# A change to a kernel

A Trainium2 kernel in Tile. Each change is traced through the code before it is run; then its result is given, and at the end why.

## The inputs

From the reference program:

~~~python
D_MODEL = 1024
BATCH = 1
SEQ = 512
DEPTH = 2
CHUNK = 64
HEAD_DIM = 64
N_MIX_HEADS = D_MODEL // HEAD_DIM
MEM_HEADS = 4
SELF_HEADS = N_MIX_HEADS - MEM_HEADS
SWA_KV_HEADS = 3
SWA_GROUP = SELF_HEADS // SWA_KV_HEADS
WINDOW = 128
WINDOW_CHUNKS = WINDOW // CHUNK
ROT_DIM = HEAD_DIM // 4
ROT_HALF = ROT_DIM // 2
ROPE_THETA = 500000.0
FOX_BLOCK = 128
MEM_LEN = 256
D_FF = ((8 * D_MODEL // 3 + 127) // 128) * 128
N_EXPERTS = 8
TOP_K = 2
EXPERT_BLOCK = 128
LN_EPS = 1e-5
NEG = -1e30
ATTN_SCALE = HEAD_DIM ** -0.5
DN_ALPHA = (2.0 * DEPTH) ** 0.25
DN_BETA = (8.0 * DEPTH) ** -0.25
N_SWA_LAYERS = (DEPTH + 1) // 2
N_FOX_LAYERS = DEPTH // 2
SWA_IN = (SELF_HEADS + 2 * SWA_KV_HEADS + MEM_HEADS) * HEAD_DIM
FOX_IN = (3 * SELF_HEADS + MEM_HEADS) * HEAD_DIM + SELF_HEADS
kernel_name = "hybrid_swa_fox_memxattn_deepnorm_moe"
_drawn_inputs = setup_inputs
def setup_inputs(seed: int = 0) -> dict:
    key = jax.random.key(seed)
    ks = jax.random.split(key, 20)
    nrm = jax.random.normal
    f32 = jnp.float32
    x = nrm(ks[0], (BATCH, SEQ, D_MODEL), f32)
    mem = nrm(ks[1], (BATCH, MEM_LEN, D_MODEL), f32)
    offset = jax.random.randint(ks[2], (BATCH, 1), 0, 1 << 16, dtype=jnp.int32)
    positions = offset + jnp.arange(SEQ, dtype=jnp.int32)[None, :]
    sd = D_MODEL ** -0.5
    sf = D_FF ** -0.5
    return {
        "x": x,
        "mem": mem,
        "positions": positions,
        "w_in_swa": nrm(ks[3], (N_SWA_LAYERS, D_MODEL, SWA_IN), f32) * sd,
        "attn_sinks": nrm(ks[4], (N_SWA_LAYERS, SELF_HEADS), f32) * 0.5,
        "w_in_fox": nrm(ks[5], (N_FOX_LAYERS, D_MODEL, FOX_IN), f32) * sd,
        "b_forget": jax.random.uniform(ks[6], (N_FOX_LAYERS, SELF_HEADS), f32, 1.0, 4.0),
        "w_mem_kv": nrm(ks[7], (DEPTH, D_MODEL, 2 * MEM_HEADS * HEAD_DIM), f32) * sd,
        "w_out": nrm(ks[8], (DEPTH, D_MODEL, D_MODEL), f32) * sd * DN_BETA,
        "ln_attn_g": 1.0 + 0.02 * nrm(ks[9], (DEPTH, D_MODEL), f32),
        "ln_attn_b": 0.02 * nrm(ks[10], (DEPTH, D_MODEL), f32),
        "w_ffn_in": nrm(ks[11], (N_SWA_LAYERS, D_MODEL, 2 * D_FF), f32) * sd,
        "w_ffn_out": nrm(ks[12], (N_SWA_LAYERS, D_FF, D_MODEL), f32) * sf * DN_BETA,
        "w_router": nrm(ks[13], (N_FOX_LAYERS, D_MODEL, N_EXPERTS), f32) * sd,
        "b_router": 0.01 * nrm(ks[14], (N_FOX_LAYERS, N_EXPERTS), f32),
        "w_exp_in": nrm(ks[15], (N_FOX_LAYERS, N_EXPERTS, D_MODEL, 2 * D_FF), f32) * sd,
        "w_exp_out": nrm(ks[16], (N_FOX_LAYERS, N_EXPERTS, D_FF, D_MODEL), f32) * sf * DN_BETA,
        "ln_ffn_g": 1.0 + 0.02 * nrm(ks[17], (DEPTH, D_MODEL), f32),
        "ln_ffn_b": 0.02 * nrm(ks[18], (DEPTH, D_MODEL), f32),
    }
def setup_inputs(seed=0):
    import zlib
    import numpy as np
    out = dict(_drawn_inputs(seed))
    spreads = {}
    factors = {'attn_sinks': 39.954, 'b_router': 3.446}
    for name, (base, spread) in spreads.items():
        noise = np.random.default_rng([zlib.crc32(name.encode()), seed]).standard_normal(out[name].shape)
        drawn = base * np.exp(spread * noise) if base else spread * noise
        out[name] = __import__('jax').numpy.asarray(drawn.astype(out[name].dtype))
    for name, factor in factors.items():
        out[name] = (out[name] * factor).astype(out[name].dtype)
    return out
~~~

## The kernel

This version passes the check below. Parts that the changes do not touch are left out, as marked.

~~~python
import math
from contextlib import ExitStack
import concourse.bass as bass
import concourse.tile as tile
from concourse import mybir
from concourse._compat import with_exitstack
FT = mybir.dt.float32
BF = mybir.dt.bfloat16
FH = mybir.dt.float16
I32 = mybir.dt.int32
AF = mybir.ActivationFunctionType
OP = mybir.AluOpType
AX = mybir.AxisListType
PSUM = bass.MemoryType.PSUM
D = 1024
S = 512
NT = S // 128
KD = D // 128
FF = 2816
KF = FF // 128
HD = 64
NH = 12
MH = 4
ML = 256
NEXP = 8
ALPHA = 4.0 ** 0.25
EPS = 1e-5
NEG = -1e30
INV_FREQ = [1.0, 0.1939227432012558, 0.03760603070259094, 0.007292664609849453,
            0.0014142135623842478, 0.00027424818836152554, 5.3182957344688475e-05, 1.0313385246263351e-05]
TWO_PI = 2.0 * math.pi
C1 = 6.28125
C2 = 1015.0 / 524288.0
C3 = TWO_PI - C1 - C2
PI_F = 3.1415925
MAGIC = 12582912.0
SW = 256.0
SX = 4.0
SM = 16.0
SA = 16.0
SQ = 8.0
SV = 8.0
SP = 4096.0
SG = 32768.0
DS = 1.0 / (SX * SW)
CS = HD ** -0.5 / (SQ * SQ)
CHUNK = 2096
PIECE = 1048
CAP = [156, 128, 148, 130, 140, 136, 168, 128]
TURN = [0, 6, 2, 5, 3, 4, 1, 7]
NDEEP = 4
LAST = NEXP - 1
CMAX = max(CAP)
FAR = 4096.0
NRAW = 3
PN = 2
KEEP = 1
PRE = 4
LDV = 2
NQK = 3
ORDS, ORDX = "WFSOTMLN", "wFSTMNLO"
SWAF = "k0+20 k1+21 k2+22 k3+23 00 10 01 11 02 12 - 03 13 - o o o o o"
FOXC = "vv vv q k hh h h - hh h h - hh h h - h h h h h h h h - - o o o oo -"
# ... lines 64 to 69 stand in the diff
GROUPS = ((0, 1024), (1024, 1024), (2048, 768))
class Weights:
    only = 0
    def __init__(self, nc, raw, hl):
        self.nc, self.raw, self.hl = nc, raw, hl
        self.first, self.chunks = [0], []
        self.dma, self.cut, self.hcut, self.hpos = 0, 0, 0, 0
        self.wait = []
        self.done = 0
        self.deep, self.more = None, 0
        self.from_ = 1 << 30
        self.piece = PIECE
        self.shut = True
    def widen(self, pool, n):
        self.deep, self.more = pool, n
    def add(self, *parts):
        for src, n in parts:
            assert n <= CHUNK
            self.chunks.append([src, n, None, None])
        self.first.append(len(self.chunks))
        return len(self.first) - 2
    def load(self):
        while self.dma < len(self.chunks):
            i = self.dma - self.from_
            if i >= 0 and self.shut:
                return
            pool, back = self.raw, NRAW
            if i >= NRAW:
                if self.deep is None:
                    return
                ring = NRAW + self.more
                pool = self.raw if i % ring < NRAW else self.deep
                back = ring
            if self.dma >= self.cut + back:
                return
            c = self.chunks[self.dma]
            t = c[2] = pool.tile([128, CHUNK], FT, name="raw", bufs=NRAW if pool is self.raw else self.more)
            src = c[0]() if callable(c[0]) else c[0]
            self.nc.sync.dma_start(split_like(t[:, :c[1]], src), src)
            self.dma += 1
            if self.only == self.dma:
                return
    def load_n(self, n):
        self.only = self.dma + n
        self.load()
        self.only = 0
    def upper(self, force):
        if self.hcut >= len(self.chunks):
            return False
        c = self.chunks[self.hcut]
        if c[3] is None:
            if self.hcut - NHL >= self.done:
                assert not force
                return False
            c[3] = [self.hl.tile([128, CHUNK], FH, name=n) for n in ("wh", "wl")]
        if c[2] is None:
            self.load()
            if c[2] is None:
                assert not force
                return False
        t, (h, l) = c[2], c[3]
        p, e = self.hpos, min(self.hpos + self.piece, c[1])
        self.nc.scalar.activation(h[:, p:e], t[:, p:e], AF.Copy, scale=SW)
        self.wait.append((t[:, p:e], h[:, p:e], l[:, p:e], e == c[1]))
        self.hpos = e
        if e == c[1]:
            self.hcut, self.hpos = self.hcut + 1, 0
        return True
    def lower(self):
        src, h, l, end = self.wait.pop(0)
        self.nc.vector.scalar_tensor_tensor(l, src, SW, h, op0=OP.mult, op1=OP.subtract)
        if end:
            self.cut += 1
            self.load()
    def tick(self, n=1, force=False):
        for _ in range(n):
            new = self.upper(force)
            if self.wait and (len(self.wait) > LAG or not new):
                self.lower()
    def need(self, i):
# ... lines 150 to 182 left out
def trunk_kernel(ctx, tc, x, mem, positions, w_in_swa, attn_sinks, w_in_fox, b_forget, w_mem_kv, w_out,
# ... lines 184 to 187 left out
    rawp = ctx.enter_context(tc.tile_pool(name="rawp", bufs=NRAW))
# ... lines 189 to 193 left out
    ps = ctx.enter_context(tc.tile_pool(name="ps", bufs=1, space=PSUM))
    ctx.enter_context(tc.manual_schedule())
    def bank(name="A"):
        return ps.tile([128, 512], FT, name="bk", tag="A", bufs=4)
    def bank2():
        return ps.tile([128, 2, 512], FT, name="bk2", tag="S", bufs=2)
# ... lines 200 to 210 left out
    W = Weights(nc, rawp, hlp)
# ... lines 212 to 256 left out
    W.from_ = len(W.chunks)
# ... lines 258 to 260 left out
    for s in range(NEXP):
        u_ei.append([add_exp(s, 0, *[((k, k + 2), (c, c + n)) for k in range(0, KD, 2)])
                     for c0, n in GROUPS for c in (c0, FF + c0)])
        if s < LAST:
# ... lines 265 to 321 left out
        R["before"] = base.tile([128, 128], BF, name="before")
        nc.vector.tensor_scalar(R["before"], jp, 0.0, None, op0=OP.is_gt)
# ... lines 324 to 334 left out
    def transposed(src, dst, t, before=lambda q: None):
# ... lines 336 to 453 left out
    def att_trans(it):
# ... lines 455 to 459 left out
        for j0 in range(0, nh * nkb, 4):
            n = min(4, nh * nkb - j0)
            b = bank().rearrange("p (k n) -> p k n", n=128)
            for j in range(n):
                hh, kb = divmod(j0 + j, nkb)
                nc.tensor.transpose(b[:, j, :], it["P"][:, hh, kb * 128:(kb + 1) * 128], identf)
            o = (slice(None), slice(j0, j0 + n))
# ... lines 467 to 486 left out
    class Att:
# ... lines 488 to 491 left out
        def step(self, it=None, fill=()):
# ... lines 493 to 506 left out
            if b:
                todo["T"] = lambda: lows.extend(att_trans(b))
# ... lines 509 to 647 left out
    W.piece = 512
# ... lines 649 to 662 left out
    W.piece = PIECE
# ... lines 664 to 1007 left out
    crow, room, full, spare, turn, first, before, ones, wr, br = [
        R[n] for n in ("crow", "room", "full", "spare", "turn", "first", "before", "ones", "wr", "br")]
# ... lines 1010 to 1047 left out
    def turn1(t):
        pT[t] = op.tile([128, 2, KD, 128], FH, name="P", bufs=3)
        transposed(xtok[:, t, :], (pT[t][:, 0], pT[t][:, 1]), 0, lambda q: pair(t, q))
# ... lines 1051 to 1064 left out
        W.shut = False
# ... lines 1066 to 1070 left out
                                 start=i == 0, stop=i == t)
        c = slice(t0, t1)
        cross(posm[:, c], posm[:, c],
              pb[:, 32 + t0 * NEXP:32 + t1 * NEXP].rearrange("p (t e) -> p t e", e=NEXP), OP.add)
    def first_list(t0, t1):
        n = t1 - t0
        own = small.tile([128, NT, NEXP], FT, name="own")[:, :n]
        cross(own, posm[:, t0:t1], oh0[:, None, :].to_broadcast([128, n, NEXP]), OP.mult)
        nc.vector.tensor_reduce(pos0[:, t0:t1], own, axis=AX.X, op=OP.add)
        for t in range(t0, t1):
            nc.vector.tensor_scalar(oh_[0][:, t, :CAP[0]], iota_c[:, :CAP[0]], pos0[:, t:t + 1], None, op0=OP.is_equal)
    C0 = CAP[0]
    CM = min(C0, 128)
    xe_out = []
    def choose(js, ts):
        for j in js:
            i, k = divmod(j, KD)
            for t in ts:
                v = rows_of(i, t)[:, k // 4, k % 4 * 128:k % 4 * 128 + 128]
                o = xe_out[i][:, k // 4, k % 4 * CM:k % 4 * CM + CM]
                nc.tensor.matmul(o, v, oh_[0][:, t, :CM], start=k % 4 == 0 and t == 0, stop=t == NT - 1,
                                 skip_group_check=True)
                if C0 > CM:
                    o = xe_out[2][:, j * (C0 - CM):(j + 1) * (C0 - CM)]
                    nc.tensor.matmul(o, v, oh_[0][:, t, CM:C0], start=j == 0 and t == 0, stop=t == NT - 1,
                                     skip_group_check=True)
    def chosen_to(XA, i, parts, f):
        for q in parts:
            if q < 2:
                o, v = XA[i][:, 4 * q:4 * q + 4, :CM], xe_out[i][:, q, :4 * CM]
            elif C0 > CM:
                n = KD * (C0 - CM)
                o, v = XA[i][:, :, CM:C0], xe_out[2][:, i * n:i * n + n]
            else:
                continue
            f(o, v.rearrange("p (k c) -> p k c", k=o.shape[1]))
    oh_ = []
    def aside(t, h, k):
        if (t, h, k) == (2, 0, 3):
            route(0)
        if (t, h, k) == (3, 0, 3):
            route(1)
            ranks(0, 2, *rank_tmp())
        if (t, h, k) == (3, 0, 5):
            turn1(2)
        if (t, h, k) == (3, 1, 3):
            route(2)
            ranks(2, 3, *rank_tmp())
        if (t, h, k) == (3, 1, 11):
            oh_.append(op.tile([128, NT, CMAX], FH, name="PTh", bufs=2))
            pb3 = bank()
            choice(pb3)
            places_of(0, 3, pb3)
        if (t, h, k) == (3, 1, 15):
            xe_out.extend([bank2(), bank2(), bank()])
    def fox_all():
        yield from mem_items(Qm, KM1, VM1, op, 6)
        for p in range(4):
            yield from fox_items(p)
        for pair in zip(fox_items(4), fox_items(5)):
            yield from pair
        yield from (None,) * 3
    def fox_fills(n):
        for ch in n:
            if ch == "v":
                yield v_fill(vs.pop(0))
            if ch == "h":
                p, h, w = order.pop(0)
                yield qk_fill(p, w, 256 * h, 256 * h + 256)
            if ch in "qk":
                for h in range(2):
                    order.remove((0, h, int(ch == "k")))
                yield qk_fill(0, int(ch == "k"))
            if ch == "o":
                yield lambda: out_half(u_o1, mixT, gb1, *out_left.pop(0), turn1, aside)
    out_left = [(t, h) for t in range(NT) for h in range(2)]
    gb1 = ln_load(op, ln_attn_g[1], ln_attn_b[1])
    order = [(p, h, w) for p in range(4) for h in range(2) for w in (1, 0)]
    order += [(p, h, w) for h in range(2) for p in (4, 5) for w in (1, 0)]
    for it, n in zip(fox_all(), FOXC.split(), strict=True):
# ... lines 1151 to 1164 stand in the diff
    for i in range(NT):
        nc.tensor.matmul(pb[:, 64:64 + NEXP], ones, selb[:, i, :], start=i == 0, stop=i == NT - 1)
    choose(range(2 * KD), [NT - 1])
    fo.close()
    mix1.close()
    cx.close()
    deepx, dp = phase("rawd")
    W.widen(dp, NDEEP)
    W.load_n(PRE)
    mex, me = phase("moe")
    def small_t(name, shape, dt=FT):
        return me.tile(shape, dt, name=name)
    g4 = small_t("g4", V4)
    posS = small_t("posS", V3)
    XE = {}
    def blocks(s):
        return [(r, min(128, CAP[s] - r)) for r in range(0, CAP[s], 128)]
    def places(pool, col, c):
        oh = pool.tile([128, NT, CMAX], FH, name="oh", bufs=2)
        for t in range(NT):
            nc.vector.tensor_scalar(oh[:, t, :c], iota_c[:, :c], col(t), None, op0=OP.is_equal)
        return oh
    def fetch(pool, oh, n, rows_too=True):
        b = bank()
        idx = pool.tile([128, 2], I32, name="idx", bufs=2)
        to = pool.tile([128, 2], I32, name="to", bufs=2)
        rows = []
        for r, m in n:
            i = r // 128
            for t in range(NT):
                nc.tensor.matmul(b[:m, 2 * i:2 * i + 2], oh[:, t, r:r + m], tid[:, t, :], start=t == 0,
                                 stop=t == NT - 1)
        for r, m in n:
            i = r // 128
            if not rows_too:
                break
            nc.vector.tensor_copy(idx[:m, i:i + 1], b[:m, 2 * i:2 * i + 1])
            g = pool.tile([128, D], FT, name=f"xg{i}")
            nc.gpsimd.indirect_dma_start(out=g[:m, :], out_offset=None, in_=x2d,
                                         in_offset=bass.IndirectOffsetOnAxis(ap=idx[:m, i:i + 1], axis=0))
            rows.append(g)
        sums_at(pool, b, n, to)
        return rows, b, idx, to
    def sums_at(pool, b, n, to):
        w = pool.tile([128, 2], FT, name="tow", bufs=2)
        for r, m in n:
            i = r // 128
            nc.vector.scalar_tensor_tensor(w[:m, i:i + 1], b[:m, 2 * i + 1:2 * i + 2], 1.0, spare[:m, i:i + 1],
                                           op0=OP.subtract, op1=OP.mult)
            nc.vector.tensor_add(to[:m, i:i + 1], w[:m, i:i + 1], b[:m, 2 * i:2 * i + 1])
    def add_rows(y, to, i, m):
        nc.gpsimd.indirect_dma_start(out=total, out_offset=bass.IndirectOffsetOnAxis(ap=to[:m, i:i + 1], axis=0),
                                     in_=y[:m, :], in_offset=None, compute_op=OP.add)
    def flip(rows, n, xe):
        for (r, m), g in zip(n, rows):
            for q in range(2):
                b = bank().rearrange("p (k n) -> p k n", n=128)
                for k in range(4):
                    nc.tensor.transpose(b[:, k, :m], g[:m, (4 * q + k) * 128:(4 * q + k + 1) * 128],
                                        identf[:m, :m])
                o = (slice(None), slice(4 * q, 4 * q + 4), slice(r, r + m))
                high(xe[0][o], b[:, :, :m], SX)
                low(xe[1][o], b[:, :, :m], SX, xe[0][o])
    def gate_pair(pool, C, w, xe, act, i, tick, nj=2):
        wh, wl = w
        b = bank2()
        for jj in range(nj):
            f = slice(jj * 128, jj * 128 + 128)
            for s in range(2):
                for k in range(KD):
                    mm3(b[:, jj, s * C:s * C + C], wh[:, s, k, f], wl[:, s, k, f], xe[0][:, k, :C], xe[1][:, k, :C],
                        k == 0, k == KD - 1)
                tick()
        b = b[:, :nj]
        sa = pool.tile([128, 4, CMAX], FT, name="sa", bufs=nj)[:, :nj]
        j = slice(nj * i, nj * i + nj)
        def first():
            nc.scalar.activation(sa[:, :, :C], b[:, :, :C], AF.Silu, scale=DS)
        def second():
            nc.vector.scalar_tensor_tensor(sa[:, :, :C], b[:, :, C:2 * C], DS * SA, sa[:, :, :C], op0=OP.mult,
                                           op1=OP.mult)
        def third():
            high(act[0][:, j, :C], sa[:, :, :C])
        def fourth():
            low(act[1][:, j, :C], sa[:, :, :C], 1.0, act[0][:, j, :C])
        return first, second, third, fourth
    def down_group(C, w, act, acc, k0, kn, tick):
        wh, wl = w
        for d in range(4):
            f = slice(d * 128, d * 128 + 128)
            o = acc[d // 2][:, (d % 2) * C:(d % 2) * C + C]
            for k in range(kn):
                kk = k0 + k
                first = kk == 0 and d % 2 == 0
                lastk = kk == KF - 1
                nc.tensor.matmul(o, wh[:, k, f], act[0][:, kk, :C], start=first, stop=False, skip_group_check=True)
                nc.tensor.matmul(o, wh[:, k, f], act[1][:, kk, :C], start=False, stop=False, skip_group_check=True)
                nc.tensor.matmul(o, wl[:, k, f], act[0][:, kk, :C], start=False, stop=lastk, skip_group_check=True)
            tick()
    def blocks_of(C, u, n, c0, nb, xe, b, tick, passes=(0, 1, 2)):
        for kk in range(0, KD, 2):
            a = W.first[u] + kk // 2
            wh = W.need_high(a) if 2 not in passes else W.need(a)[0]
            wl = None if 2 not in passes else W.need(a)[1]
            for f in range(nb):
                o = b[:, f // 2, (f % 2) * C:(f % 2) * C + C]
                for k in (kk, kk + 1):
                    c = (k - kk) * n + c0 + f * 128
                    for p in passes:
                        w = (wl if p == 2 else wh)[:, c:c + 128]
                        nc.tensor.matmul(o, w, xe[p == 1][:, k, :C], start=p == 0 and k == 0 and f % 2 == 0,
                                         stop=p == 2 and k == KD - 1, skip_group_check=True)
            if nb == 4 or kk % 4:
                tick()
            if c0 + nb * 128 == n and 2 in passes:
                W.free(u, kk // 2 + 1)
    def quad(C, b, up, sa, act, j0, nb):
        v = b[:, :nb // 2, :2 * C].rearrange("p a (f c) -> p a f c", c=C)
        sv = sa[:, :nb, :C].rearrange("p (a f) c -> p a f c", f=2)
        j = slice(j0, j0 + nb)
        if not up:
            return [lambda: nc.scalar.activation(sv, v, AF.Silu, scale=DS)]
        return [lambda: nc.vector.scalar_tensor_tensor(sv, v, DS * SA, sv, op0=OP.mult, op1=OP.mult),
                lambda: high(act[0][:, j, :C], sa[:, :nb, :C]),
                lambda: nc.gpsimd.tensor_sub(act[1][:, j, :C], sa[:, :nb, :C], act[0][:, j, :C])]
    def down_wide(C, u, act, acc, k0, kn, tick):
        wh, wl = unit(u, D)
        for j in range(0, kn, 2):
            for d in range(KD):
                c = slice(d * 128, d * 128 + 128)
                o = acc[d // 2][:, (d % 2) * C:(d % 2) * C + C]
                for k in (j, j + 1):
                    kk = k0 + k
                    first = kk == 0 and d % 2 == 0
                    nc.tensor.matmul(o, wh[:, k, c], act[0][:, kk, :C], start=first, stop=False, skip_group_check=True)
                    nc.tensor.matmul(o, wh[:, k, c], act[1][:, kk, :C], start=False, stop=False, skip_group_check=True)
                    nc.tensor.matmul(o, wl[:, k, c], act[0][:, kk, :C], start=False, stop=kk == KF - 1,
                                     skip_group_check=True)
                if d % 4 == 3:
                    tick()
            if j + 2 < kn:
                W.free(u, j // 2 + 1)
    def rows_out(s, C, acc, g, to):
        yt = mx.tile([128, KD, CMAX], FT, name="yt")
        def lift(q):
            nc.scalar.activation(yt[:, 2 * q:2 * q + 2, :C], acc[q][:, :2 * C].rearrange("p (d c) -> p d c", c=C),
                                 AF.Copy, scale=1.0 / (SA * SW * SG))
        def turn_back(r, m, h, yr):
            i, c = r // 128, slice(512 * h, 512 * h + 512)
            b = bank()
            for d in range(4):
                nc.tensor.transpose(b[:m, d * 128:(d + 1) * 128], yt[:, 4 * h + d, r:r + m], identf)
            nc.scalar.activation(yr[:m, c], b[:m, :], AF.Identity, scale=g[:m, i:i + 1])
            if s == LAST - 1:
# ... lines 1319 to 1325 stand in the diff
        return steps
    def join(x, m, c, b, g, st):
        nc.vector.scalar_tensor_tensor(x[:m, c], b[:m, :], g, x[:m, c], op0=OP.mult, op1=OP.add)
        nc.vector.bn_stats(st, x[:m, c])
    def down_direct(C, w, act, acc, k0, kn, tick, cols=((0, 512),), between=None):
        wh, wl = w
        for c0, c1 in cols:
            o, c = (acc[0][:C, c0:c1] if len(acc) == 1 else acc[c0 // 256][:C, :256]), slice(c0, c1)
            for k in range(kn):
                kk = k0 + k
                a, b = act[0][:, kk, :C], act[1][:, kk, :C]
                nc.tensor.matmul(o, a, wh[:, k, c], start=kk == 0, stop=False, skip_group_check=True)
                nc.tensor.matmul(o, a, wl[:, k, c], start=False, stop=False, skip_group_check=True)
                nc.tensor.matmul(o, b, wh[:, k, c], start=False, stop=kk == KF - 1, skip_group_check=True)
                if k % 2:
                    tick()
            if between:
                between(c0, c1)
    def down_rows(pool, C, n, acc, put):
        yt = pool.tile([128, 4, CMAX], FT, name="yt")
        for q in range(2):
            nc.scalar.activation(yt[:, 2 * q:2 * q + 2, :C],
                                 acc[q][:, :2 * C].rearrange("p (d c) -> p d c", c=C), AF.Copy, scale=1.0 / (SA * SW))
        def later():
            for r, m in n:
                b = bank()
                for d in range(4):
                    nc.tensor.transpose(b[:m, d * 128:(d + 1) * 128], yt[:, d, r:r + m], identf)
                put(r, m, b)
        return later
    V2 = [128, NEXP, NEXP]
    a2, b2, c2 = small_t("a2", V2), small_t("b2", V2), small_t("c2", V2)
    cnt, key, slot, cntS, nits, cum8 = [small_t(n, [128, NEXP]) for n in ("cnt", "key", "slot", "cntS", "nits", "cum8")]
    ose = small_t("ose", V2)
    more = small_t("more", [128, NEXP, NT])
    toti = small_t("toti", [128, 1], I32)
    def look(o, m, v, tmp):
        cross(tmp, m, v[:, None, :].to_broadcast(V2), OP.mult)
        nc.vector.tensor_reduce(o, tmp, axis=AX.X, op=OP.add)
    top = small_t("top", [128, NEXP])
    over = small_t("over", [128, NEXP, NT])
    tot = small_t("tot", [128, 1])
    def beyond():
        nc.vector.max(out=top, in_=key)
        cross(over, top[:, :, None].to_broadcast([128, NEXP, NT]), full, OP.is_gt)
        nc.vector.tensor_reduce(tot, over.rearrange("p a b -> p (a b)"), axis=AX.X, op=OP.add)
        nc.vector.tensor_copy(toti, tot)
    def order_of():
        nc.vector.scalar_tensor_tensor(key, oh0, FAR * NEXP, first, op0=OP.mult, op1=OP.add)
        nc.vector.scalar_tensor_tensor(key, pb[:, 64:64 + NEXP], float(NEXP), key, op0=OP.mult, op1=OP.add)
        nc.vector.tensor_copy(cnt, pb[:, 64:64 + NEXP])
        cross(a2, key[:, None, :].to_broadcast(V2), key[:, :, None].to_broadcast(V2), OP.is_gt)
        nc.vector.tensor_reduce(slot, a2, axis=AX.X, op=OP.add)
        cross(ose, slot[:, None, :].to_broadcast(V2), turn[:, :, None].to_broadcast(V2), OP.is_equal)
        look(cntS, ose, cnt, b2)
        cross(more, cntS[:, :, None].to_broadcast([128, NEXP, NT]), room, OP.is_gt)
    def lower(o, v):
        nc.vector.tensor_scalar(o, v, SX, None, op0=OP.mult)
    XE[0] = XA
    chosen_to(XA, 0, range(3), lambda o, v: high(o, v, SX))
    chosen_to(XA, 1, range(2), lower)
    chosen_to(XA, 1, range(2, 3), lambda o, v: high(o, v, SX))
    xTx.close()
    eidf = small_t("eidf", [128, NEXP])
    eid = small_t("eid", [128, NEXP], I32)
    sel = [small_t("sel1", V3), small_t("sel2", V3)]
    t3 = small_t("t3", V3)
    pr = small_t("pr", [128, 8, NT])
    gt = small_t("gt", [128, 6, NT])
    gateE = small_t("gateE", V3)
    gateS = small_t("gateS", V3)
    parts = small_t("parts", [128, NT, NEXP, 3], FH)
    def chosen(o, i, v):
        cross(t3, sel[i], v, OP.mult)
        nc.vector.tensor_reduce(o, t3, axis=AX.X, op=OP.add)
    def lists():
        look(eidf, ose, iota8, a2)
        nc.vector.tensor_copy(eid, eidf)
        cross(g4, ose[:, None, :, :].to_broadcast(V4), posm[:, :, None, :].to_broadcast(V4), OP.mult)
        nc.vector.tensor_reduce(posS, g4, axis=AX.X, op=OP.add)
# ... lines 1406 to 1445 left out
    W.piece = PIECE
# ... lines 1447 to 1449 left out
    pend, calm = [], []
    def late_work():
        while pend:
            pend.pop(0)()
    def tick():
        if pend:
            pend.pop(0)()
        if calm:
            next(chores, None)
        W.tick(1 if W.hcut >= W.done + LEAD else 2)
    X = {}
    st6 = small_t("st6", [128, 2, 12])
    st7 = small_t("st7", [128, 24])
    def own_gates(s, oh, b):
        g = me.tile([128, 2], FT, name="gown", bufs=2)
        for r, m in blocks(s):
            i = r // 128
            o = b[:m, 8 + 3 * i:11 + 3 * i]
            for t in range(NT):
                nc.tensor.matmul(o, oh[:, t, r:r + m], parts[:, t, s, :], start=t == 0, stop=t == NT - 1)
        for r, m in blocks(s):
            i = r // 128
            o = b[:m, 8 + 3 * i:11 + 3 * i]
            nc.vector.tensor_reduce(g[:m, i:i + 1], o, axis=AX.X, op=OP.add)
        return g
    def residual(s, rows):
        X[s] = [me.tile([128, D], FT, name="x6"), rows[1]] if len(rows) > 1 else [rows[0]]
        for (r, m), x, o in zip(blocks(s), X[s], rows):
            nc.scalar.activation(x[:m, :], o[:m, :], AF.Copy, scale=ALPHA)
    def sums_of(s, idx):
        for i, (r, m) in enumerate(blocks(s)):
            nc.gpsimd.indirect_dma_start(out=X[s][i][:m, :], out_offset=None, in_=total,
                                         in_offset=bass.IndirectOffsetOnAxis(ap=idx[:m, i:i + 1], axis=0),
                                         compute_op=OP.add)
    def rows_done(s, i, st, to):
        m = blocks(s)[i][1]
        norm_rows(X[s][i][:m, :], st[:m, :], 1.0, gbx, m)
        nc.gpsimd.indirect_dma_start(out=out[0], out_offset=bass.IndirectOffsetOnAxis(ap=to[:m, i:i + 1], axis=0),
                                     in_=X[s][i][:m, :], in_offset=None, bounds_check=S - 1, oob_is_err=False)
    def token_sums(t):
        nc.gpsimd.dma_start(xtok[:, t, :], total[t * 128:(t + 1) * 128, :], accum_op=OP.add)
    mvs = small_t("mvs", [128, NT, 2])
    lnw = small_t("lnw4", [128, 4, NT])
    def stats(t):
        st = small.tile([128, 12], FT, name="st")
        for h in range(2):
            nc.vector.bn_stats(st[:, 6 * h:6 * h + 6], xtok[:, t, 512 * h:512 * h + 512])
        nc.vector.bn_aggr(mvs[:, t, :], st)
    def norm_out(t, gb):
        centred(xtok[:, t, :], mvs[:, t, 0:1], lnw[:, 3, t:t + 1], gb, 128)
        nc.scalar.dma_start(out[0, t * 128:(t + 1) * 128, :], xtok[:, t, :])
    jobs = {}
    def at(s, i, f):
        jobs.setdefault((s, i), []).append(f)
    L6 = LAST - 1
    at(L6 - 1, 9, lambda: residual(L6, rows))
    at(L6, 5, lambda: sums_of(L6, at_[L6][0]))
    for t in range(NT):
        at(L6, 5, lambda t=t: token_sums(t))
        at(L6, 7 if t < 2 else 8, lambda t=t: stats(t))
        at(L6, 10 + t, lambda t=t: norm_out(t, gbx))
    at(L6, 9, lambda: inverse(lnw, mvs[:, :, 1], 1.0))
    at(L6, 9, lambda: residual(LAST, rows))
    for i in range(len(blocks(L6))):
        at(LAST, 11 + i, lambda i=i: rows_done(L6, i, st6[:, i, :], at_[L6][1]))
    g7 = small_t("g7", [128, 1])
    at(LAST, 2, lambda: nc.vector.tensor_scalar(g7[:CAP[LAST]], G[LAST][:CAP[LAST], 0:1],
                                              1.0 / (SA * SW * SG), None, op0=OP.mult))
    at(LAST, 4, lambda: sums_of(LAST, at_[LAST][0]))
    at_, G = {}, {}
    yl = xtok[:, 0, :]
    for s in range(NEXP):
        C = CAP[s]
        act = [mx.tile([128, KF, CMAX], FH, name=f"act{i}", bufs=1) for i in range(2)]
        halves_of = [(u_ei[s][2 * g + up], n, c, min(4, (n - c) // 128), up, (c0 + c) // 128)
                     for g, (c0, n) in enumerate(GROUPS) for up in range(2) for c in range(0, n, 512)]
        sas = {}
        for i, (u, n, c, nb, up, j0) in enumerate(halves_of):
            if not up:
                sas[j0] = mx.tile([128, 4, CMAX], FT, name="sa", bufs=2)
            if (s, i) == (0, 0):
                ahead = [bank2(), bank2()]
                for v, b in zip(halves_of[:2], ahead):
                    blocks_of(C, *v[:4], XE[s], b, lambda: None, (0, 1))
            if s == 0 and i < 2:
                b = ahead[i]
                blocks_of(C, u, n, c, nb, XE[s], b, tick, (2,))
            else:
                b = bank2()
                blocks_of(C, u, n, c, nb, XE[s], b, tick)
            pend.extend(quad(C, b, up, sas[j0], act, j0, nb))
            if (s, i) == (0, 3):
                calm.append(True)
            if (s, i) == (0, 9):
                G[0] = own_gates(0, oh0_, bank())
            if (s, i) == (0, 2):
                oh0_ = places(me, lambda t: pos0[:, t:t + 1], CAP[0])
            if (s, i) == (0, 3):
                _, _, *at_[0] = fetch(me, oh0_, blocks(0), False)
            if s + 1 < NEXP:
                if i == 2:
                    oh = places(me, lambda t: posS[:, t, s + 1:s + 2], CAP[s + 1])
                if i == 4:
                    rows, _, *at_[s + 1] = fetch(me, oh, blocks(s + 1))
                if i == (6 if s else 10):
# ... lines 1555 to 1560 stand in the diff
            acc = [bank() for _ in range(4)]
            for gi, u in enumerate(u_eo[s]):
                kn = min(4, KF - 4 * gi)
                down_wide(C, u, act, acc, 4 * gi, kn, tick)
                W.free(u)
                for f in jobs.get((s, 11 + gi), ()):
                    f()
            pend.extend(rows_out(s, C, acc, G[s], at_[s][1]))
        else:
            for gi, u in enumerate(u_eo[s]):
                h, (k0, kn) = gi // 3, KG[gi % 3]
                if k0 == 0:
                    acc = [bank() for _ in range(1 + h)]
                last = k0 + kn == KF
                def rest(c0, c1, acc=acc, h=h):
                    for q in range(c0, c1, 256):
                        c, i = slice(512 * h + q, 512 * h + q + 256), 2 * h + q // 256
                        v = acc[1][:, :256] if h and q else acc[0][:, q:q + 256]
                        pend.append(lambda c=c, i=i, v=v: (join(X[s][0], C, c, v, g7[:C, :], st7[:C, 6 * i:6 * i + 6]),
                                                           nc.scalar.activation(yl[:C, c], v[:C], AF.Identity, scale=g7[:C])))
                    if h:
                        late_work()
                down_direct(C, unit(u, 512), act, acc, k0, kn, tick, ((0, 256), (256, 512)) if h else ((0, 512),),
                            rest if last else None)
                W.free(u)
                for f in jobs.get((s, 11 + gi), ()):
                    f()
    late_work()
    rows_done(LAST, 0, st7, at_[LAST][1])
    mxx.close()
    nit = nc.values_load(toti[0:1, 0:1], min_val=0, max_val=NEXP * NT,
                         skip_runtime_bounds_check_because="a count of blocks, at most four for each expert")
    lx, lp = phase("over")
    with tc.If(nit > 0, preferred_fallthrough_block=False):
        C = CAP[LAST]
        itc = lp.tile([128, 1], FT, name="itc")
        nc.gpsimd.memset(itc, 0.0)
        add_rows(yl, at_[LAST][1], 0, C)
        with tc.For_i(0, nit) as _:
            z = lp.tile([128, 8, NEXP], FT, name="z")
            nc.vector.tensor_reduce(nits, more, axis=AX.X, op=OP.add)
            look(cum8, upto8, nits, c2)
            nc.vector.tensor_scalar(z[:, 0], cum8, itc, None, op0=OP.is_le)
            nc.vector.tensor_reduce(z[:, 1, 0:1], z[:, 0], axis=AX.X, op=OP.add)
            nc.vector.tensor_scalar(z[:, 2], iota8, z[:, 1, 0:1], None, op0=OP.is_equal)
            nc.vector.tensor_sub(z[:, 3], cum8, nits)
            cross(z[:, 3], z[:, 3], z[:, 2], OP.mult)
            nc.vector.tensor_reduce(z[:, 1, 1:2], z[:, 3], axis=AX.X, op=OP.add)
            nc.vector.tensor_sub(z[:, 1, 1:2], itc, z[:, 1, 1:2])
            cross(z[:, 4], crow, z[:, 2], OP.mult)
            nc.vector.tensor_reduce(z[:, 1, 2:3], z[:, 4], axis=AX.X, op=OP.add)
            nc.vector.scalar_tensor_tensor(z[:, 1, 2:3], z[:, 1, 1:2], 128.0, z[:, 1, 2:3], op0=OP.mult, op1=OP.add)
            cross(z[:, 5], eidf, z[:, 2], OP.mult)
            nc.vector.tensor_reduce(z[:, 1, 3:4], z[:, 5], axis=AX.X, op=OP.add)
            ei = lp.tile([128, 2], I32, name="ei")
            nc.vector.tensor_copy(ei[:, 0:1], z[:, 1, 3:4])
            nc.vector.tensor_scalar(z[:, 6], iota8, z[:, 1, 3:4], None, op0=OP.is_equal)
            nc.vector.tensor_scalar(itc, itc, 1.0, None, op0=OP.add)
            pc = lp.tile([128, NT, NEXP], FT, name="pc")
            pq = lp.tile([128, NT], FT, name="pq")
            cross(pc, posS, wide(z[:, 2]), OP.mult)
            nc.vector.tensor_reduce(pq, pc, axis=AX.X, op=OP.add)
            nc.vector.tensor_scalar(pq, pq, z[:, 1, 2:3], None, op0=OP.subtract)
            gq = lp.tile([128, NT], FT, name="gq")
            cross(pc, gateE, wide(z[:, 6]), OP.mult)
            nc.vector.tensor_reduce(gq, pc, axis=AX.X, op=OP.add)
            er = nc.sync.value_load(ei[0:1, 0:1], min_val=0, max_val=NEXP - 1)
            n = [(0, 128)]
            xe = [lp.tile([128, KD, 128], FH, name=f"xe{i}") for i in range(2)]
            act = [lp.tile([128, KF, 128], FH, name=f"act{i}") for i in range(2)]
            oh = places(lp, lambda t: pq[:, t:t + 1], 128)
            rows, b, _, to = fetch(lp, oh, n)
            flip(rows, n, xe)
            ohf = lp.tile([128, NT, 128], FT, name="yrow")
            nc.vector.tensor_copy(ohf, oh[:, :, :128])
            for t in range(NT):
                nc.tensor.matmul(b[:, 8:9], ohf[:, t, :], gq[:, t:t + 1], start=t == 0, stop=t == NT - 1)
            gr = lp.tile([128, 1], FT, name="gr")
            nc.vector.tensor_copy(gr, b[:, 8:9])
            def here(srcs):
                h, l = [hlp.tile([128, CHUNK], FH, name=v) for v in ("wh", "wl")]
                r = rawp.tile([128, CHUNK], FT, name="raw", bufs=NRAW)
# ... lines 1643 to 1699 left out
~~~

## The check

Each version is built for the chip and then run in the instruction-level simulator with its race detector on. The run must end, and the outputs must be finite and agree with the reference within bounds. A version can fail by a data race, a semaphore race, a deadlock, NaN or inf, wrong values, a read of memory that it has not written, or a refusal by the build. The simulator fills memory that was never written with NaN and refuses most reads of bytes that still belong to an earlier tile. Tile gives a tile its slot at its first write; tiles of one tag take their slots in the order in which the code first writes them, while other ready work may be reordered; a deadlock over slots is found when the kernel is built. The race detector takes semaphore waits and drains, with what follows from them, as order. Queue order serves between TensorE's matmuls and transposes, except in the row-tile case below; on another engine it does not order a compute instruction's write after an earlier compute instruction's read, whatever the distance. It also counts as data races, when nothing orders them, two engines on one PSUM bank and 32-partition quadrant, reads included; two matmuls from different row tiles of one tiling mode into one bank and quadrant; and two Pool instructions in which different Q7 cores both read or both write the same 16 partitions, the cores being counted from each operand's start partition. A wait on an engine's compute instruction covers its earlier compute instructions. Most reads of SBUF or PSUM bytes last written under another tensor's name are refused, padding included.

## Change 1, to the kernel above

~~~diff
--- before.py
+++ after.py
@@ -64,6 +64,7 @@
 BO = "m0mm1m23"
 NHL = 7
 LAG = 1
+REST = 3
 LEAD = 6
 QUADS = KF // 4
 KG = ((0, 8), (8, 7), (15, 7))
@@ -1151,14 +1152,13 @@
         att.step(it, list(fox_fills(n)))
     assert not order and not vs
     finish(u_o1, mixT, gb1, out_left, turn1, aside)
+    turn1(NT - 1)
     first_list(0, NT - 1)
-    turn1(NT - 1)
-    choose(range(0, 8), range(3))
     pb = bank()
     route(NT - 1, pb)
     for _ in range(4):
         W.upper(True)
-    choose(range(8, 2 * KD), range(3))
+    choose(range(2 * KD), range(3))
     ranks(NT - 1, NT, *rank_tmp())
     places_of(NT - 1, NT, pb)
     first_list(NT - 1, NT)
@@ -1319,7 +1319,7 @@
                 join(X[s][i], m, c, b, g[:m, i:i + 1], st6[:m, i, 6 * h:6 * h + 6])
             if h:
                 add_rows(yr, to, i, m)
-        steps = [lambda: (lift(0), lift(1)), lambda: (lift(2), lift(3))]
+        steps = [lambda: (lift(0), lift(1)), lambda: (lift(2), lift(3))] + [lambda: None] * REST
         for r, m in blocks(s):
             yr = mx.tile([128, D], FT, name="yr", bufs=2)
             steps += [lambda r=r, m=m, h=h, yr=yr: turn_back(r, m, h, yr) for h in range(2)]
@@ -1555,6 +1555,8 @@
                     G[s + 1] = own_gates(s + 1, oh, bank())
                 if i == 8:
                     ready(s + 1, rows)
+            if (s, i) == (LAST, 0):
+                W.piece = CHUNK
             for f in jobs.get((s, i), ()) if i < 11 else ():
                 f()
         if s < LAST:
~~~

### Trace

1. Hunks.
 - `REST = 3`: a new constant.
 - Fox tail: `turn1(NT - 1)` moves before `first_list(0, NT - 1)`. `pb = bank()`, `route` and four `W.upper(True)` move before one merged `choose`. Touched: tags "P", "PTh" and A, `xe_out`.
 - `rows_out`: three empty steps between the lifts and the turn-backs. Touched: queue `pend`, tags A and S.
 - `W.piece = CHUNK` at (7, 0): width of the `raw` to `wh`/`wl` pieces.

2. `turn1` against `first_list`. `turn1(3)` takes the fourth of `turn1`'s own "P" tiles, a tag with `bufs=3`; `route(0)`, `route(1)` and `route(2)` ran in `aside`, before it in both versions. `first_list` reads `posm` and writes `pos0` and `oh_[0]`, none of which `turn1`'s printed lines write. `oh_[0]` is still written for t = 0..2 before `choose(range(2 * KD), range(3))` reads it. This swap holds on the printed lines; `transposed` and `pair` are left out.

3. Does the merged `choose` alter accumulation bits? j runs 0..15 in order as before. `xe_out[2]` starts only at j=0, t=0, and 16*28 = 448 columns fit 512. Each bank of `xe_out[0]` and `xe_out[1]` starts at k%4==0, t==0. `route(NT - 1, pb)` has its own bank, so its `start` clears nothing of `xe_out`. As the Trainium skill's PSUM page states, the clearing covers only that bank and the written quadrants.

4. Slots in the tail. A: `pb` is now first written before `xe_out[2]`; both stay live across the last `choose`, as before, so two of four remain. S: `xe_out[0]` and `xe_out[1]` still take both slots, `xe_out[0]` a little later. `route` receives its bank. The weight counters see the same four `upper` calls. The bodies of `route` and `ranks` are left out.

5. `W.piece = CHUNK`. `e = min(self.hpos + self.piece, c[1])` bounds a piece even when hpos is 1048, and `assert n <= CHUNK` bounds the chunk. `lower` works on the very slices stored in `wait`. No index overruns. `need` is left out.

6. Length of `pend`. For s=0, C=156, so `blocks(0)` is [(0,128),(128,28)]. The steps are 2 lifts, 3 empties and 4 turn-backs: 9, against 6 before. Is `pend` empty when they are appended? `down_wide` ticks 4 times for kn=4 and 2 times for the last kn=2, 22 in all, against at most four quad steps left over. It is empty.

7. Expert s=1 by hand. `blocks_of` with nb=4 issues matmuls, then ticks, at kk=0,2,4,6: four pops per half.
 - i=0, bank2 slot 0: pops lift, lift, empty, empty. Left: empty, tb, tb, tb, tb; silu0 is appended, making 6.
 - i=1, bank2 slot 1: pops empty, tb, tb, tb. Left: tb, silu0; silu1 is appended.
 - i=2: `b = bank2()` needs a third tile of tag S with `bufs=2`. Its first matmul is issued before any tick of this half.
 
 Was silu0, the only reader of half 0's bank, issued by then? No: it is popped at the second tick of i=2.
 With the old 6 steps: i=0 leaves 2 plus silu0, and i=1 pops all three, so the slot was free.

8. Can the late silu0 still run? TensorE's order is half 2's kk=0 matmuls, waiting for slot 0, then the last turn-back's `nc.tensor.transpose`. ScalarE's order is that turn-back's `activation(yr[:m, c], b[:m, :], ...)`, which needs the transposes, then silu0. So the matmul waits on silu0, silu0 is behind the `yr` activation, that waits on the transpose, and the transpose is behind the matmul. The cycle closes. The PSUM page gives ScalarE as strict FIFO and matmuls as in program order.

9. Does anything drain `pend` in between? `late_work()` is called only in the LAST branch and at the end; `jobs` for s=1 holds nothing. Does the scheduler lift the transposes over the blocked matmul? `tc.manual_schedule()` is entered for the whole kernel, which points to the written order. Its exact freedom is not printed. That is the remaining doubt.

10. One-block experts, for completeness: s=1 gives 2+3+2 = 7 steps. i=0 leaves 3 plus silu0, and i=1 pops all 4. Only two-block experts break the count, and s=0 is the first. For s=6 the turn-backs finish within i=2 of expert 7, ahead of the (7,4) `sums_of`, so data order there is unaffected.

11. Weighing: the tail reordering and the wider piece look sound. The three empty steps push half 0's reader past the first write of the third S tile, with a TensorE/ScalarE cycle through the last turn-back. The forecast is a slot deadlock, found when the kernel is built; a scheduler that reorders the ready transposes would escape it.

Verdict before the run: it deadlocks (chance of passing: 22 in 100).

### Result

The version deadlocked.

~~~text
DeadlockException: Deadlock detected!
Tile bk2_11282 (needed by I-11283, InstMatmult from kernel.py::1275) is waiting for a slot of tag 'S' of pool 'ps' (bufs=2); all of that tag's slots are held by bk2_11032, bk2_11145.
Tile raw_11322 (needed by I-11323, InstDMACopy from kernel.py::109) is waiting for a slot of tag 'raw' (without tag= or offset=, a tile's tag is its name) of pool 'rawp' (bufs=3); all of that tag's slots are held by raw_10886, raw_11242, raw_11280.
If the tiles on a line above must be live at the same time, raise bufs= for their tag or give some of them another tag.
  line 1698, in kernel: with tile.TileContext(nc) as tc:
~~~

## Trying a fix

Step 7 found it: `bk2_11282` is the third tag 'S' tile, its two slots held by `bk2_11032` and `bk2_11145`; the `raw_11322` line likely follows. Eight pops precede that matmul, so two-block `rows_out` may queue seven steps before silu0: one empty step, while one-block experts keep `REST`.

~~~diff
--- before.py
+++ after.py
@@ -1320,5 +1320,6 @@
             if h:
                 add_rows(yr, to, i, m)
-        steps = [lambda: (lift(0), lift(1)), lambda: (lift(2), lift(3))] + [lambda: None] * REST
+        steps = [lambda: (lift(0), lift(1)), lambda: (lift(2), lift(3))]
+        steps += [lambda: None] * (REST - 2 * (len(blocks(s)) - 1))
         for r, m in blocks(s):
             yr = mx.tile([128, D], FT, name="yr", bufs=2)
~~~

Both block counts now queue seven steps, and silu0 is the eighth pop, at the last tick of half 1, before the third S tile is written. No slack remains, but every early half has nb=4 and so four ticks. Tags A and "yr" keep their order. The risk left is `W.piece = CHUNK` in the last expert, which the deadlock hid: its index arithmetic holds, while `need` is left out. A pass is the likelier outcome. Chance of passing: 87 in 100.

The patched version passed the check.

The run confirms that the slot deadlock is gone and that nothing in the tail reordering or `W.piece = CHUNK` fails beside it; the patched version was not run on a chip. The patch cures the fault for the check. It gives up two of three empty steps in six of the seven `rows_out` calls; of them, s=1 alone keeps three. No run tested the other hunks alone.

## Why change 1 failed

The deciding rule comes from the code and the first run's message: tag 'S' has `bufs=2`, so the first matmul of half 2 waits for the reader of half 0's bank. Four pops in each of halves 0 and 1 put that Silu ahead of the matmul if at most seven steps stand before it. With nine, the last turn-back is issued after the matmul and before the Silu, which closes the cycle of step 8. Eight steps were not run; they would put the Silu behind the matmul with no turn-back between. Before the change six steps for a two-block expert protected these lines, with one pop to spare.

On a chip. The build stops while the instructions are being ordered, so no program exists and nothing reaches a chip.

The trace in hindsight. The forecast of the trace was right, and by the right cause. Step 7 decided it with its count of `pend`; step 8 supplied the cycle through the last turn-back, and steps 6 and 10 hold in their counts.

The first result settles step 9's doubt: the scheduler did not lift the transposes over the blocked matmul under `tc.manual_schedule()`. Steps 2, 4 and 5 rested partly on left-out bodies (`transposed`, `pair`, `route`, `ranks`, `need`). The patched version keeps the printed tail order and `W.piece = CHUNK`, and its pass supports them.

To carry over. When steps are added to a deferred queue that also holds the readers of a two-slot PSUM tag, count pops per half, using the expert with the longest backlog. A reader of half n issued before the first write of half n+2 is clear of this cycle. A reader issued later closes it where work ahead of it on its own engine waits for TensorE work behind that write.
